# A change to a kernel

A Trainium2 kernel in Tile. Each change is traced through the code before it is run; then its result is given, and at the end why.

## The inputs

From the reference program:

~~~python
D_MODEL = 1024
BATCH = 1
SEQ = 256
DEPTH = 2
F32 = jnp.float32
GRID_W = 64
CTX_LEN = 256
EPS = 1e-6
LRU_WIDTH = D_MODEL // 2
LRU_BLOCKS = 8
LRU_BLOCK = LRU_WIDTH // LRU_BLOCKS
LRU_C = 8.0
CONV_W = 4
CONV_PAD = (2, 1)
GLA_HEADS = 4
GLA_DK = 64
GLA_DV = 128
GLA_KEY = GLA_HEADS * GLA_DK
GLA_VAL = GLA_HEADS * GLA_DV
GLA_RANK = 16
GLA_TAU = 16.0
GLA_CHUNK = 64
MIX_WIDTH = LRU_WIDTH + GLA_VAL
EVEN_SPLITS = (LRU_WIDTH, LRU_WIDTH, GLA_KEY, GLA_KEY, GLA_VAL, GLA_VAL, GLA_RANK, GLA_RANK)
EVEN_IN = sum(EVEN_SPLITS)
ATT_HEADS = 8
KV_HEADS = 2
Q_PER_KV = ATT_HEADS // KV_HEADS
HEAD_DIM = 128
ROPE_THETA = 10000.0
Q_BLOCK = 128
QKV_SPLITS = (ATT_HEADS * HEAD_DIM, KV_HEADS * HEAD_DIM, KV_HEADS * HEAD_DIM)
QKV_WIDTH = sum(QKV_SPLITS)
N_GROUPS = 4
EXPERTS_PER_GROUP = 4
N_EXPERTS = N_GROUPS * EXPERTS_PER_GROUP
EXPERT_HIDDEN = 512
TOP_K = 2
kernel_name = "hybrid_rglru_gla_gqa_hmoe_dit"
~~~

## The kernel

This version passes the check below. Parts that the changes do not touch are left out, as marked.

~~~python
from contextlib import ExitStack
import numpy as np
import concourse.bass as bass
import concourse.tile as tile
from concourse import mybir
from concourse._compat import with_exitstack
from concourse.masks import make_identity
F32 = mybir.dt.float32
F32R = mybir.dt.float32r
BF16 = mybir.dt.bfloat16
I32 = mybir.dt.int32
AF = mybir.ActivationFunctionType
ALU = mybir.AluOpType
AX = mybir.AxisListType
PSUM = bass.MemoryType.PSUM
DRAM = bass.MemoryType.DRAM
P = 128
D = 1024
KD = D // P
NTOK = 512
EPS = 1e-6
NE = 16
FAR = 16384.0
HEADS = 4
CH = 64
GELU_C = 0.7978845608028654
ADA_PER = 3
N_TMP0 = 27
N_TMP1 = 22
N_ACC = 4
N_RAW = 5
N_SPLIT = 4
@with_exitstack
def backbone(ctx, tc, I, out, dbg=None):
    nc = tc.nc
    act, dve, pool, pe, sp = nc.scalar, nc.vector, nc.gpsimd, nc.tensor, nc.sync
    const = ctx.enter_context(tc.tile_pool(name="const", bufs=1))
    rt = ctx.enter_context(tc.tile_pool(name="rt", bufs=1))
    raw_p = ctx.enter_context(tc.tile_pool(name="raw", bufs=N_RAW))
    split_p = ctx.enter_context(tc.tile_pool(name="split", bufs=N_SPLIT))
    acc_p = ctx.enter_context(tc.tile_pool(name="acc", bufs=N_ACC, space=PSUM))
    aux_p = ctx.enter_context(tc.tile_pool(name="aux", bufs=3, space=PSUM))
    ada_p = ctx.enter_context(tc.tile_pool(name="ada", bufs=1, space=PSUM))
    dram = ctx.enter_context(tc.tile_pool(name="dram", bufs=1, space=DRAM))
    def D_(name, ap):
        if dbg is not None:
            dbg(name, ap)
    def acc():
        return acc_p.tile([P, 512], F32, tag="acc", name="acc")
    def aux():
        return aux_p.tile([P, 512], F32, tag="aux", name="aux")
    order, where = [], {}
    slots = [(raw_p, "raw")] * N_RAW
    def plan(key, src):
        where[key] = len(order)
        order.append((key, src))
    def plan_unit(name, w, b):
        for h in range(2):
            plan((name, b, h), w[b, :, h * 2048:(h + 1) * 2048])
    def ada_src(l, j, k):
        return I["w_ada"][l].rearrange("(p k) n -> p k n", k=KD)[:, k, j * 2048:(j + 1) * 2048]
    loaded = {}
    state = {"next": 0, "turn": 0}
    def feed(key):
        i = where[key]
        while state["next"] < min(len(order), i + len(slots)):
            k, src = order[state["next"]]
            pl, tag = slots[state["turn"] % len(slots)]
            r = pl.tile([P, 2048], F32, tag=tag, name="raw")
            sp.dma_start(r, src)
            loaded[k] = r
            state["next"] += 1
            state["turn"] += 1
        return loaded.pop(key)
# ... lines 75 to 90 left out
    def w13(n, l, e, h):
        w = I[("w1", "w3")[n]][l, e].rearrange("(p k) n -> p (k n)", k=KD)
        plan((n, l, e, h), w[:, h * 2048:(h + 1) * 2048])
    def w2_(l, e, h):
        w = I["w2"][l, e].rearrange("(p k) n -> p (k n)", k=4)
        plan((2, l, e, h), w[:, h * 2048:(h + 1) * 2048])
# ... lines 97 to 116 left out
    ident = const.tile([P, P], F32, name="ident")
    make_identity(nc, ident)
    cT = const.tile([P, KD, 32], F32, name="cT")
    pool.memset(cT, 0.0)
    cv = const.tile([P, KD, 2], F32, name="cv")
    sp.dma_start(cv, I["cvec"])
    ce = const.tile([P, KD, 2], F32, name="ce")
    act.activation(ce, cv, AF.Exp, scale=-1.0)
    dve.tensor_scalar(ce, ce, 1.0, None, op0=ALU.add)
    dve.reciprocal(ce, ce)
    dve.tensor_tensor(cT[:, :, 0:2], cv, ce, op=ALU.mult)
    half_neg = const.tile([P, 16], F32, name="half_neg")
    pool.memset(half_neg, -0.5)
    def rsqrt(dst, ssum, n, scale):
        v = const.tile([P, n], F32, tag="rs_v", name="rs_v", bufs=4)
        t = const.tile([P, n], F32, tag="rs_t", name="rs_t", bufs=4)
        dve.tensor_scalar(v, ssum, scale, EPS, op0=ALU.mult, op1=ALU.add)
        pool.tensor_tensor(dst, v, half_neg[:, 0:n], op=ALU.pow)
        dve.tensor_tensor(t, dst, dst, op=ALU.mult)
        dve.scalar_tensor_tensor(t, t, -0.5, v, op0=ALU.mult, op1=ALU.mult)
        dve.scalar_tensor_tensor(dst, t, 1.5, dst, op0=ALU.add, op1=ALU.mult)
    mods = {}
    ada_ps = {}
    def ada_step(l, j, k):
        if k == 0:
            ada_ps["ps"] = ada_p.tile([P, 512], F32, tag="ada", name="ada")
            m = const.tile([P, 512], F32, tag="mod", name=f"mod{l}{j}", bufs=5)
            pool.memset(m, 0.0)
            for i in range(2):
                pool.dma_start(m.rearrange("(c r) n -> c r n", r=32)[:, i, :], I["b_ada"][l, j])
            mods[l, j] = m
        ps, m = ada_ps["ps"], mods[l, j]
        r = feed(("ada", l, j, k))
        for c in range(4):
            pe.matmul(ps[32 * c:32 * c + 32, :], cT[:, k, :], r[:, c * 512:(c + 1) * 512],
                      start=(k == 0), stop=(k == KD - 1))
        if k == KD - 1:
            dve.tensor_tensor(m, ps, m, op=ALU.add)
    ada_todo = [(l, j, k) for l in range(2) for j in range(3) for k in range(KD)]
    def ada_go(n):
        for _ in range(min(n, len(ada_todo))):
            ada_step(*ada_todo.pop(0))
    n1c = const.tile([P, 2, KD], F32, name="n1c")
    def ada_cols(l):
        ps = aux()
        for q in range(4):
            pe.transpose(ps[:, q * P:(q + 1) * P], mods[l, 0][:, q * P:(q + 1) * P], ident)
        v = ps.rearrange("p (q c r) -> p q c r", q=4, c=4)
        A1 = const.tile([P, KD, 2], F32, name=f"A1{l}")
        B1 = const.tile([P, KD, 2], F32, name=f"B1{l}")
        for h in range(2):
            n = n1c[:, l, 4 * h:4 * h + 4].unsqueeze(2).to_broadcast([P, 4, 2])
            dve.scalar_tensor_tensor(A1[:, 4 * h:4 * h + 4, :], v[:, :, 2 + h, 0:2], 1.0, n,
                                     op0=ALU.add, op1=ALU.mult)
            dve.tensor_copy(B1[:, 4 * h:4 * h + 4, :], v[:, :, h, 0:2])
        return A1, B1
    def rows(alloc, i, m, c):
        if i:
            t = alloc("modc")
            for cc in (c, c + 1):
                pool.dma_start(t[32 * cc:32 * cc + 1, :], m[32 * cc + i:32 * cc + i + 1, :])
            m = t
        out_ = []
        for h in range(2):
            b = alloc("row")
            pool.partition_broadcast(b, m[32 * (c + h):32 * (c + h) + 1, :])
            out_.append(b)
        return out_
    def scale2(alloc, l):
        n2 = alloc("n2")[0:64, :]
        pool.dma_start(n2, I["n2rows"][l])
        dve.scalar_tensor_tensor(n2, mods[l, 2][0:64, :], 1.0, n2, op0=ALU.add, op1=ALU.mult)
        return n2
    def split(src, on_act=True):
        hi = split_p.tile([P, 1024], F32R, tag="hi", name="whi")
        lo = split_p.tile([P, 1024], F32R, tag="lo", name="wlo")
        with tc.high_priority():
            if on_act:
                act.activation(hi, src, AF.Copy)
            else:
                dve.tensor_copy(hi, src)
            dve.tensor_tensor(lo, src, hi.bitcast(F32), op=ALU.subtract)
        return hi, lo
    def mm3(ps, a, b, first, last):
        pe.matmul(ps, a[0], b[0], start=first, stop=False)
        pe.matmul(ps, a[0], b[1], start=False, stop=False)
        pe.matmul(ps, a[1], b[0], start=False, stop=last)
    def unit_cols(name, b, hT, done, tokens_still, tiles=range(4), halves=(0, 1), after=None, on_act=True):
        hh, hl = hT
        pss = {m: acc() for m in tiles}
        for n, h in enumerate(halves):
            raw = feed((name, b, h))
            for q in range(2):
                wh, wl = split(raw[:, q * 1024:(q + 1) * 1024], on_act)
                for m in tiles:
                    for kk in range(2):
                        k = 4 * h + 2 * q + kk
                        first, last = n + q + kk == 0, n + q + kk == 3
                        tok = slice(m * P, (m + 1) * P)
                        if tokens_still:
                            w = [x[:, kk * 512:(kk + 1) * 512] for x in (wh, wl)]
                            mm3(pss[m], (hh[:, k, tok], hl[:, k, tok]), w, first, last)
                        else:
                            w = [x[:, kk * 512 + m * P:kk * 512 + (m + 1) * P] for x in (wh, wl)]
                            mm3(pss[m], w, (hh[:, k, :], hl[:, k, :]), first, last)
                    if n + q == 2:
                        done(m, pss[m])
            if after:
                after()
    xres = const.tile([P, 4, D], F32, name="xres")
    def norm_T(l, hp, tmp):
        ss = const.tile([P, 4], F32, name=f"ss1{l}")
        rs = const.tile([P, 4], F32, name=f"rs1{l}")
        hhi = hp.tile([P, KD, NTOK], F32R, tag="hhi", name="hhi")
        hlo = hp.tile([P, KD, NTOK], F32R, tag="hlo", name="hlo")
        for t in range(4):
            jk = split_p.tile([P, D], F32R, tag="hi", name="jk")
            act.activation(jk, xres[:, t, :], AF.Square, accum_out=ss[:, t:t + 1])
            rsqrt(rs[:, t:t + 1], ss[:, t:t + 1], 1, 1.0 / D)
        xn = []
        for t in range(4):
            x = xres[:, t, :] if l == 0 else hp.tile([P, D], F32, tag="x4", name=f"xn{t}", bufs=4)
            dve.tensor_scalar(x, xres[:, t, :], rs[:, t:t + 1], None, op0=ALU.mult)
            xn.append(x)
        if l == 0:
            ada_go(KD)
        A1, B1 = ada_cols(l)
        for k in range(KD):
            ps = aux()
            for t in range(4):
                pe.transpose(ps[:, t * P:(t + 1) * P], xn[t][:, k * P:(k + 1) * P], ident)
            xt = tmp("xt")
            act.activation(xt, ps, AF.Copy)
            for i, sl in ((1, slice(0, 256)), (0, slice(256, 512))):
                dve.tensor_scalar(xt[:, sl], xt[:, sl], A1[:, k, i:i + 1], B1[:, k, i:i + 1],
                                  op0=ALU.mult, op1=ALU.add)
            act.activation(hhi[:, k, :], xt, AF.Copy)
            dve.tensor_tensor(hlo[:, k, :], xt, hhi[:, k, :].bitcast(F32), op=ALU.subtract)
        return hhi, hlo
    rwt = rt.tile([P, 2, KD, 32], F32, name="rwt")
    rbt = rt.tile([P, 2, 20], F32, name="rbt")
    summer = rt.tile([P, 32], F32, name="summer")
    pri = rt.tile([P, 4], F32, name="pri")
    tri = rt.tile([P, 2, P], BF16, name="tri")
    iota = rt.tile([P, P], F32, name="iota")
    tid = rt.tile([P, 4], F32, name="tid")
    def load_router():
        pool.dma_start(rwt, I["rw"])
        pool.dma_start(rbt, I["rb"])
        pool.dma_start(summer, I["summer"])
        pool.dma_start(pri, I["pri"])
        pool.dma_start(iota, I["iota"])
        pool.dma_start(tid, I["tid"])
        pool.memset(tri, 1.0)
        pool.affine_select(tri[:, 0, :], tri[:, 0, :], pattern=[[1, P]], compare_op=ALU.is_gt, fill=0.0,
                           base=0, channel_multiplier=-1)
    h2d = {l: dram.tile([(4, 2)[l] * P, D], F32, name=f"h2d{l}") for l in range(2)}
    yd = {l: dram.tile([2 * (4, 2)[l] * P, D], F32, name=f"yd{l}") for l in range(2)}
    class Route:
        pass
    def route(l, NT, hp, tmp, stream, h2_of):
        R = Route()
        t0, NTK = 4 - NT, NT * P
        def st(name, *shape):
            return rt.tile([P, NT, *shape], F32, tag=name, name=name)
        n2 = scale2(tmp, l)
        A2, B2 = {}, {}
        pl = aux()
        for t in range(NT):
            i = stream(t)
            if i not in A2:
                A2[i] = rows(tmp, i, n2, 0)
                B2[i] = rows(tmp, i, mods[l, 1], 2)
        R.h2 = []
        for t in range(NT):
            i = stream(t)
            x = xres[:, t0 + t, :]
            ss, rs = (rt.tile([P, 1], F32, tag=f"r2{n}{t}", name="r2") for n in range(2))
            jk = split_p.tile([P, D], F32R, tag="hi", name="jk")
            act.activation(jk, x, AF.Square, accum_out=ss)
            rsqrt(rs, ss, 1, 1.0 / D)
            h2 = h2_of(t)
            R.h2.append(h2)
            hv = h2.rearrange("q (k p) -> q p k", k=KD)
            for n in range(2):
                a = tmp("xa2")
                dve.scalar_tensor_tensor(a, x[:, n * 512:(n + 1) * 512], rs, A2[i][n], op0=ALU.mult, op1=ALU.mult)
                dve.tensor_tensor(hv[:, n * 64:(n + 1) * 64, :], a.rearrange("q (p k) -> q p k", k=KD),
                                  B2[i][n].rearrange("q (p k) -> q p k", k=KD), op=ALU.add)
            if l == 0:
                sp.dma_start(h2d[l][t * P:(t + 1) * P, :], h2)
            for hf in range(2):
                ps = aux()
                for kk in range(4):
                    k = 4 * hf + kk
                    pe.transpose(ps[:, kk * P:(kk + 1) * P], h2[:, k * P:(k + 1) * P], ident)
                hT = tmp("h2T")
                act.activation(hT, ps, AF.Copy)
                for kk in range(4):
# ... lines 316 to 326 left out
        def bc(a, n=4):
            return a.to_broadcast([P, NT, n])
        def first_max(x, nm):
            m, eq, km, oh = st(nm + "m", 1), st(nm + "e", 4), st(nm + "k", 1), st(nm + "o", 4)
            dve.tensor_reduce(m, x, axis=AX.X, op=ALU.max)
            dve.tensor_tensor(eq, x, bc(m), op=ALU.is_equal)
            dve.tensor_tensor(eq, eq, pri3, op=ALU.mult)
            dve.tensor_reduce(km, eq, axis=AX.X, op=ALU.max)
            dve.tensor_tensor(oh, pri3, bc(km), op=ALU.is_equal)
            return m, oh
# ... lines 337 to 348 left out
        M = [st(f"M{k}", 4, 4) for k in range(2)]
# ... lines 350 to 353 left out
        M = [m.rearrange("p t g e -> p t (g e)") for m in M]
        Mb = rt.tile([P, NT, NE], BF16, tag="Mb", name="Mb")
# ... lines 356 to 372 left out
        cnt = rt.tile([P, 1], F32, tag="cnt", name="cnt")
        R.cnt = rt.tile([P, 1], I32, tag="cnti", name="cnti")
        dve.tensor_reduce(cnt, pp[:, 64:64 + NE], axis=AX.X, op=ALU.max)
        dve.tensor_copy(R.cnt, cnt)
        def prepare():
# ... lines 378 to 380 left out
            for k in range(2):
                dve.tensor_tensor(tp_, M[k], pos, op=ALU.mult)
                dve.tensor_reduce(R.pk[k], tp_, axis=AX.X, op=ALU.add)
                v = rt.tile([P, NT, 3, NE], F32, tag=f"vals{k}", name=f"vals{k}")
                row = rt.tile([P, NT], F32, tag=f"dst{k}", name=f"dst{k}")
# ... lines 386 to 389 left out
        def tables(base, nm, alloc):
# ... lines 391 to 397 left out
            w = rt.tile([P, NE], F32, tag=nm + "w", name=nm + "w")
            ix = rt.tile([P, 2 * NE], I32, tag=nm + "i", name=nm + "i")
            far = rt.tile([P, 2 * NE], F32, tag=nm + "f", name=nm + "f")
# ... lines 401 to 407 left out
    def gather(l, dst, idx):
        n = h2d[l].shape[0]
        pool.indirect_dma_start(out=dst, out_offset=None, in_=h2d[l],
                                in_offset=bass.IndirectOffsetOnAxis(ap=idx, axis=0),
                                bounds_check=n - 1, oob_is_err=False)
    def scatter(l, idx, src):
        n = yd[l].shape[0]
        pool.indirect_dma_start(out=yd[l], out_offset=bass.IndirectOffsetOnAxis(ap=idx, axis=0),
                                in_=src, in_offset=None, bounds_check=n - 1, oob_is_err=False)
    def spare(l, wk, d4, e, jx, jw):
        ci = wk.tile([P, 2], I32, tag="ci", name="ci")
        cw = wk.tile([P, 1], F32, tag="cw", name="cw")
# ... lines 420 to 432 left out
        he = wk.tile([P, 4, P], F32, tag="he", name="hev")
        for m in range(4):
# ... lines 435 to 442 left out
            sl = wk.tile([P, 512], F32, tag="sl", name="slv")
            act.activation(sl[:, 0:P], ps[:, 0:P], AF.Silu)
            dve.tensor_tensor(he[:, m, :], sl[:, 0:P], ps[:, P:2 * P], op=ALU.mult)
        ps = aux()
        for k in range(4):
            pe.transpose(ps[:, k * P:(k + 1) * P], he[:, k, :], ident)
        hT = wk.tile([P, 512], F32, tag="sl", name="hTv")
        act.activation(hT, ps, AF.Copy)
        y = d4("yv")
        for m in range(4):
            wt = d4("wv")
            src = I["w2"][l, bass.ds(e, 1)].rearrange("o (k p) n -> (o p) k n", p=P)
            sp.dma_start(wt.rearrange("p (k n) -> p k n", k=4), src[:, :, m * 256:(m + 1) * 256])
            ps = aux()
            for k in range(4):
                pe.matmul(ps[:, 0:256], hT[:, k * P:(k + 1) * P], wt[:, k * 256:(k + 1) * 256],
                          start=(k == 0), stop=(k == 3))
            act.activation(y[:, m * 256:(m + 1) * 256], ps[:, 0:256], AF.Copy, scale=cw)
        scatter(l, ci[:, 1:2], y)
    for t in range(4):
        src = I["ctx"] if t < 2 else I["x"]
        sp.dma_start(xres[:, t, :], src[(t % 2) * P:(t % 2 + 1) * P, :])
    pa = ExitStack()
    hp = pa.enter_context(tc.tile_pool(name="hp", bufs=1))
    tp = pa.enter_context(tc.tile_pool(name="tp", bufs=N_TMP0))
    def tmp(name="t"):
        return tp.tile([P, 512], F32, tag="t", name=name)
    pool.dma_start(n1c, I["n1c"])
    pcol = const.tile([P, 4, 12], F32, name="pcol")
    pool.dma_start(pcol, I["pcol"])
    bd = {}
    for d in range(2):
        for g in range(2):
            bd[g, d] = tmp(f"bd{g}{d}")
            pool.dma_start(bd[g, d], I["bd"][g, d])
    hT = norm_T(0, hp, tmp)
    hb = const.tile([P, 4, 4], F32, name="hb")
    dve.tensor_scalar(hb, pcol[:, :, 5:9], 0.5, None, op0=ALU.mult)
    lam = pcol[:, :, 9:11]
    sp4, nsp4, e_, w_, w2s, s_ = (const.tile([P, 4, 2], F32, name=f"lam{n}") for n in range(6))
    act.activation(e_, lam, AF.Abs)
# ... lines 484 to 498 left out
    xa = hp.tile([P, 4, 518], F32, tag="xa", name="xa")
    for o in (0, 1, 258, 259, 260, 517):
        pool.memset(xa[:, :, o:o + 1], 0.0)
    def take_xa(m, ps):
        v = xa[:, m, :].rearrange("p (s n) -> p s n", s=2)
        act.activation(v[:, :, 2:258], ps.rearrange("p (s n) -> p s n", s=2), AF.Copy)
        um = tmp(f"u{m}")
        u3 = um.rearrange("p (s n) -> p s n", s=2)
        dve.tensor_scalar(u3, v[:, :, 0:256], pcol[:, m, 0:1], pcol[:, m, 4:5], op0=ALU.mult, op1=ALU.add)
        for j in range(1, 4):
            dve.scalar_tensor_tensor(u3, v[:, :, j:j + 256], pcol[:, m, j:j + 1], u3,
                                     op0=ALU.mult, op1=ALU.add)
        u[m] = um
    def lru(d):
        A, B, Q = {}, {}, {}
        for m in range(4):
            blk = slice(m * P, (m + 1) * P)
            pr, pi = aux(), aux()
            pe.matmul(pr, bd[0, d][:, blk], u[m], start=True, stop=True)
            pe.matmul(pi, bd[1, d][:, blk], u[m], start=True, stop=True)
            th, a, b, q = tmp("th"), tmp("a"), tmp("b"), tmp("q")
            act.activation(th, pr, AF.Tanh, scale=0.5, bias=hb[:, m, d:d + 1])
            act.activation(b, pi, AF.Tanh, scale=0.5, bias=hb[:, m, 2 + d:3 + d])
            act.activation(a, th, AF.Exp, scale=nsp4[:, m, d:d + 1], bias=nsp4[:, m, d:d + 1])
            act.activation(th, th, AF.Tanh, scale=sp4[:, m, d:d + 1], bias=sp4[:, m, d:d + 1])
            dve.scalar_tensor_tensor(b, b, 1.0, u[m], op0=ALU.add, op1=ALU.mult)
            pool.tensor_tensor(q, a, a, op=ALU.mult)
            dve.scalar_tensor_tensor(q, q, 1.0, th, op0=ALU.add, op1=ALU.mult)
            A[m], B[m], Q[m] = a, b, q
        for m in range(4):
            act.activation(Q[m], Q[m], AF.Sqrt, scale=0.25)
        for m in range(4):
            a, b = A[m], B[m]
            pool.tensor_tensor(b, b, Q[m], op=ALU.mult)
            h = tmp("h")
            if d == 0:
                dve.tensor_tensor_scan(h, a, b, 0.0, op0=ALU.mult, op1=ALU.add)
                hsum[m] = h
            else:
                for s, init in ((0, 0.0), (256, h[:, 0:1])):
                    sl = slice(s, s + 256)
                    dve.tensor_tensor_scan(h[:, sl][:, ::-1], a[:, sl][:, ::-1], b[:, sl][:, ::-1],
                                           init, op0=ALU.mult, op1=ALU.add)
                pool.tensor_tensor(hsum[m], hsum[m], h, op=ALU.add)
    unit_cols("w_in", 0, hT, take_xa, False)
    gbc = const.tile([P, 2, 2], F32, name="gbc")
    pool.dma_start(gbc, I["gbc"])
    gnb = const.tile([P, P], F32, name="gnb")
    pool.dma_start(gnb, I["gnb"])
    msk = const.tile([P, 2, P], I32, name="msk")
    pool.dma_start(msk, I["gmask"])
    wlr = hp.tile([P, KD, 32], F32, name="wlr")
    pool.dma_start(wlr, I["w_lr"])
    lru(0)
    qk = {}
    def take_qk(m, ps):
        qk[m] = tmp(f"qk{m}")
        with tc.high_priority():
            act.activation(qk[m], ps, AF.Copy)
    unit_cols("w_in", 1, hT, take_qk, False, after=lambda: ada_go(ADA_PER))
    lru(1)
    wg4 = tmp("wg4")
    pool.dma_start(wg4, I["wg4"])
    plr = aux()
    for kk in range(2):
        for c in range(4):
            k = 2 * c + kk
            hf = tmp("hf")
            dve.tensor_tensor(hf, hT[0][:, k, :].bitcast(F32), hT[1][:, k, :].bitcast(F32), op=ALU.add)
            pe.matmul(plr[32 * c:32 * c + 32, :], wlr[:, k, :], hf, start=(kk == 0), stop=(kk == 1))
    lrp = tmp("lrp")
    act.activation(lrp, plr, AF.Copy)
    v_ = {}
    def take_v(m, ps):
        v_[m] = tmp(f"v{m}")
        with tc.high_priority():
            act.activation(v_[m], ps, AF.Copy)
    unit_cols("w_in", 2, hT, take_v, True, after=lambda: ada_go(ADA_PER))
    g_, qg, kg, kdT, dec = {}, {}, {}, {}, {}
    for d in range(2):
# ... lines 579 to 581 left out
        for ct in range(2):
            pz = aux()
            pe.matmul(pz, wg4[:, d * 256 + ct * P:d * 256 + (ct + 1) * P], lrp, start=True, stop=True)
            az, mz = tmp("az"), tmp("mz")
            bias = gbc[:, d, ct:ct + 1]
# ... lines 587 to 594 left out
    for d in range(2):
        for ct in range(2):
# ... lines 597 to 604 left out
            dc = const.tile([P, 8], F32, name=f"dec{d}{ct}")
# ... lines 606 to 616 left out
    S = {}
# ... lines 618 to 640 left out
    def take_r(m, ps):
        th = tmp("rth")
        act.activation(th, ps, AF.Tanh, scale=0.5)
        dve.scalar_tensor_tensor(th, th, 1.0, ps, op0=ALU.add, op1=ALU.mult)
        th3 = th.rearrange("p (h e) -> p h e", h=4)
        dve.scalar_tensor_tensor(th3, th3, 0.5, gnb.unsqueeze(1).to_broadcast([P, 4, P]),
                                 op0=ALU.mult, op1=ALU.mult)
        sg[m] = th
    unit_cols("w_in", 3, hT, take_r, True, after=lambda: ada_go(ADA_PER))
    oss = const.tile([P, 16], F32, name="oss")
    ors = const.tile([P, 16], F32, name="ors")
# ... lines 652 to 693 left out
    mhi = hp.tile([P, KD, NTOK], F32R, tag="hhi", name="mhi")
    mlo = hp.tile([P, KD, NTOK], F32R, tag="hlo", name="mlo")
# ... lines 696 to 705 left out
    def take_ga(m, ps):
        x2, x3 = tmp("ga2"), tmp("ga3")
        act.activation(x2, ps, AF.Square)
        dve.tensor_scalar(x2, x2, 0.044715, 1.0, op0=ALU.mult, op1=ALU.add)
        dve.tensor_tensor(x3, x2, ps, op=ALU.mult)
        act.activation(x3, x3, AF.Tanh, scale=GELU_C)
        dve.scalar_tensor_tensor(x3, x3, 1.0, ps, op0=ALU.add, op1=ALU.mult)
        dve.scalar_tensor_tensor(x3, x3, 0.5, hsum[m], op0=ALU.mult, op1=ALU.mult)
        ya[m] = x3
    unit_cols("w_in", 4, hT, take_ga, False, after=lambda: ada_go(ADA_PER))
    for b in range(4):
        ps = aux()
        for t in range(4):
            pe.transpose(ps[:, t * P:(t + 1) * P], yb[t][:, b * P:(b + 1) * P], ident)
        act.activation(mhi[:, 4 + b, :], ps, AF.Copy)
        dve.tensor_tensor(mlo[:, 4 + b, :], ps, mhi[:, 4 + b, :].bitcast(F32), op=ALU.subtract)
# ... lines 722 to 728 left out
    g1 = [rows(tmp, i, mods[0, 1], 0) for i in range(2)]
    for n in range(2):
        def add_res(t, ps, n=n):
            y = tmp("y")
            sl = slice(n * 512, (n + 1) * 512)
            dve.tensor_tensor(y, ps, g1[int(t < 2)][n], op=ALU.mult)
            dve.tensor_tensor(xres[:, t, sl], xres[:, t, sl], y, op=ALU.add)
        unit_cols("w_out", n, (mhi, mlo), add_res, True, halves=(1, 0),
                  after=lambda n=n: ada_go(ADA_PER if n == 0 else 0))
    for t in range(4):
        D_(f"x1{t}", xres[:, t, :])
    h2x = {}
    def h2_of(t):
        if t % 2 == 0:
            h2x[t // 2] = hp.tile([P, 2, D], F32, tag="xa", name="h2x")
        return h2x[t // 2][:, t % 2, :]
    R = route(0, 4, hp, tmp, lambda t: int(t < 2), h2_of)
    R.prepare()
    ix, wgt = R.tables(0, "t0", tmp)
    ada_go(100)
    pa.close()
    pm = ExitStack()
    wk = pm.enter_context(tc.tile_pool(name="wk", bufs=2))
    def d4(name):
        return wk.tile([P, D], F32, tag="d4", name=name, bufs=5)
# ... lines 754 to 760 left out
    def prep_x(e):
# ... lines 762 to 765 left out
        xh = wk.tile([P, KD, P], F32R, tag="xh", name="xh")
        xl = wk.tile([P, KD, P], F32R, tag="xl", name="xl")
# ... lines 768 to 776 left out
    def hidden(e, n, h):
        if h == 0:
            hs[e, n] = acc()
        raw = feed((n, 0, e, h))
        xh, xl = xs[e]
        for q in range(2):
            wh, wl = split(raw[:, q * 1024:(q + 1) * 1024])
            for kk in range(2):
                k = 4 * h + 2 * q + kk
                mm3(hs[e, n], (xh[:, k, :], xl[:, k, :]), [x[:, kk * 512:(kk + 1) * 512] for x in (wh, wl)],
                    k == 0, k == KD - 1)
# ... lines 788 to 790 left out
    for e in range(NE):
        hidden(e, 0, 1)
        sl = wk.tile([P, 512], F32, tag="sl", name="sl")
# ... lines 794 to 796 left out
        he = wk.tile([P, 4, P], F32, tag="he", name="he")
        dve.tensor_tensor(he.rearrange("q k p -> q p k"), sl.rearrange("q (p k) -> q p k", k=4),
                          hs[e, 1].rearrange("q (p k) -> q p k", k=4), op=ALU.mult)
        ps = aux()
        for k in range(4):
            pe.transpose(ps[:, k * P:(k + 1) * P], he[:, k, :], ident)
        hh = wk.tile([P, 512], F32R, tag="hh", name="hh")
        hl = wk.tile([P, 512], F32R, tag="hl", name="hl")
        act.activation(hh, ps, AF.Copy)
        dve.tensor_tensor(hl, ps, hh.bitcast(F32), op=ALU.subtract)
        if e + 1 < NE:
            hidden(e + 1, 0, 0)
        py = [acc(), acc()]
# ... lines 810 to 824 left out
    def rowt(name):
        return wk.tile([P, 512], F32, tag="g2", name=name, bufs=4)
    g2 = [rows(rowt, i, mods[0, 2], 2) for i in range(2)]
    def add_moe(l, d4, t, NT, g2):
        ya, yb = d4("ya"), d4("yb")
        for k, y in ((0, ya), (1, yb)):
            act.dma_start(y, yd[l][(k * NT + t) * P:(k * NT + t + 1) * P, :])
        dve.tensor_tensor(ya, ya, yb, op=ALU.add)
        for n in range(2):
            sl = slice(n * 512, (n + 1) * 512)
            x = xres[:, 4 - NT + t, sl]
            dve.tensor_tensor(ya[:, sl], ya[:, sl], g2[n], op=ALU.mult)
            dve.tensor_tensor(x, x, ya[:, sl], op=ALU.add)
    for t in range(4):
        add_moe(0, d4, t, 4, g2[int(t < 2)])
    pm.close()
    for t in range(4):
        D_(f"x2{t}", xres[:, t, :])
    pb = ExitStack()
    hp1 = pb.enter_context(tc.tile_pool(name="hp1", bufs=1))
    tp1 = pb.enter_context(tc.tile_pool(name="tp1", bufs=N_TMP1))
    def tmp1(name="t"):
        return tp1.tile([P, 512], F32, tag="t", name=name)
    rope = hp1.tile([P, 2, 2, 64], F32, name="rope")
    pool.dma_start(rope, I["rope"])
    qkn = hp1.tile([P, 2, P], F32, name="qkn")
    pool.dma_start(qkn, I["qkn"])
    hT = norm_T(1, hp1, tmp1)
    def heads(raw, w, n, t):
        hs_ = hp1.tile([P, n], F32, tag="hs", name="hs", bufs=4)
        rs = hp1.tile([P, n], F32, tag="hr", name="hr", bufs=4)
        jk = hp1.tile([P, P], F32, tag="jk", name="jk", bufs=2)
# ... lines 857 to 881 left out
    def take_kv(t, ps):
        r = tmp1("kv")
        act.activation(r, ps, AF.Copy)
        vv[t] = r[:, 256:512]
        z = heads(r, 1, 2, t)
        pt = aux()
        for g in range(2):
            pe.transpose(pt[:, g * P:(g + 1) * P], z[:, g * P:(g + 1) * P], ident)
        for g in range(2):
            act.activation(kT[g][:, t * P:(t + 1) * P], pt[:, g * P:(g + 1) * P], AF.Copy)
    unit_cols("w_qkv", 2, hT, take_kv, True)
    qT = {}
    def take_q(b):
        def f(t, ps):
            r = tmp1("q")
            act.activation(r, ps, AF.Copy)
            z = heads(r, 0, 4, t)
            pt = aux()
            for h in range(4):
                pe.transpose(pt[:, h * P:(h + 1) * P], z[:, h * P:(h + 1) * P], ident)
            qT[b, t] = tmp1("qT")
            act.activation(qT[b, t], pt, AF.Copy)
        return f
    for b in range(2):
        unit_cols("w_qkv", b, hT, take_q(b), True, (2, 3))
    ohi = hp1.tile([P, KD, 256], F32R, tag="hhi", name="ohi")
    olo = hp1.tile([P, KD, 256], F32R, tag="hlo", name="olo")
    SC = float(P) ** -0.5
    for h in range(8):
        b, g = h // 4, h // 4
        pT = {}
        for t in (2, 3):
            ps = acc()
            pe.matmul(ps, qT[b, t][:, (h % 4) * P:(h % 4 + 1) * P], kT[g], start=True, stop=True)
            mx = hp1.tile([P, 1], F32, tag="mx", name="mx", bufs=4)
            sm = hp1.tile([P, 1], F32, tag="sm", name="sm", bufs=4)
            dve.tensor_reduce(mx, ps, axis=AX.X, op=ALU.max)
            dve.tensor_scalar(mx, mx, -SC, None, op0=ALU.mult)
            p = tmp1("p")
            act.activation(p, ps, AF.Exp, scale=SC, bias=mx, accum_out=sm)
            dve.reciprocal(sm, sm)
            dve.tensor_scalar(p, p, sm, None, op0=ALU.mult)
            pt = aux()
            for k in range(4):
                pe.transpose(pt[:, k * P:(k + 1) * P], p[:, k * P:(k + 1) * P], ident)
            for k in range(2):
                if t == 2:
                    pT[k] = tmp1("pT")
                dst = pT[k].rearrange("p (k n) -> p k n", k=2)[:, :, (t - 2) * P:(t - 1) * P]
                act.activation(dst, pt[:, k * 256:(k + 1) * 256].rearrange("p (k n) -> p k n", k=2), AF.Copy)
# ... lines 932 to 937 left out
    g1 = rows(tmp1, 0, mods[1, 1], 0)
    for n in range(2):
        def add_res1(t, ps, n=n):
            y = tmp1("y")
            x = xres[:, 2 + t, n * 512:(n + 1) * 512]
            dve.tensor_tensor(y, ps, g1[n], op=ALU.mult)
            dve.tensor_tensor(x, x, y, op=ALU.add)
        unit_cols("w_o", n, (ohi, olo), add_res1, True, (0, 1))
    R = route(1, 2, hp1, tmp1, lambda t: 0, lambda t: xres[:, t, :])
    pb.close()
    pm = ExitStack()
    wk = pm.enter_context(tc.tile_pool(name="wk1", bufs=2))
    HC = P // 2
    def d4b(name):
        return wk.tile([P, D], F32, tag="d4", name=name, bufs=5)
    def rowt1(name):
        return wk.tile([P, 512], F32, tag="g2", name=name, bufs=2)
    g2 = rows(rowt1, 0, mods[1, 2], 2)
    rv = nc.values_load(R.cnt[0:1, 0:1], min_val=0, max_val=2 * P)
    with tc.If(rv > HC):
# ... lines 958 to 964 left out
        for base in range(HC, 2 * P, P):
            jx, jw = R.tables(base, "tv", d4b)
            with tc.For_i(0, NE, 1) as e:
                spare(1, wk, d4b, e, jx, jw)
        for t in range(2):
            add_moe(1, d4b, t, 2, g2)
    mt = rt.tile([P, 2, NE], F32, name="mt")
    pm_ = rt.tile([P, 2, NE], F32, name="pm_")
    wt = rt.tile([P, 2, NE], F32, name="wt")
    tw = rt.tile([P, 2, NE], F32, name="tw")
# ... lines 975 to 977 left out
    OH, CT = [], {}
    for t in range(2):
        oh = wk.tile([P, NE, HC], F32, name=f"OH{t}", bufs=1)
# ... lines 981 to 988 left out
    def gather_pair(p):
        x = wk.tile([P, KD, P], F32, tag="xT", name="xT")
        for hf in range(2):
            ps = ada_p.tile([P, 512], F32, tag="ada", name="gat")
# ... lines 993 to 1003 left out
    OW = []
    for t in range(2):
        ow = wk.tile([P, NE, HC], F32, name=f"OW{t}", bufs=1)
        pool.tensor_tensor(ow, OH[t], wt[:, t, :].unsqueeze(2).to_broadcast([P, NE, HC]), op=ALU.mult)
        OW.append(ow)
    def both(ps, p, lhsT, raws, sl, first, last):
        for o in range(2):
            pe.matmul(ps[o * HC:(o + 1) * HC, :], lhsT[:, o * HC:(o + 1) * HC], raws[o][:, sl], start=first, stop=last)
    for p in range(NE // 2):
# ... lines 1013 to 1021 left out
        sl = wk.tile([P, 512], F32, tag="sl", name="sl")
        act.activation(sl, ps_[0], AF.Silu)
        he = wk.tile([P, 4, P], F32, tag="he", name="he")
        dve.tensor_tensor(he.rearrange("q k p -> q p k"), sl.rearrange("q (p k) -> q p k", k=4),
                          ps_[1].rearrange("q (p k) -> q p k", k=4), op=ALU.mult)
        ps = ada_p.tile([P, 512], F32, tag="ada", name="heT")
        for k in range(4):
            pe.transpose(ps[:, k * P:(k + 1) * P], he[:, k, :], ident)
        hT_ = wk.tile([P, 512], F32, tag="hT", name="hT")
        act.activation(hT_, ps, AF.Copy)
        ps = ada_p.tile([P, 512], F32, tag="ada", name="cT")
        for t in range(2):
            pe.transpose(ps[:, t * P:(t + 1) * P], OW[t][:, 2 * p:2 * p + 2, :].rearrange("p e s -> p (e s)"), ident)
        ct_ = wk.tile([P, 256], F32, tag="ct", name="ct")
        act.activation(ct_, ps[:, 0:256], AF.Copy)
        py = [aux(), aux()]
# ... lines 1038 to 1044 left out
        y = wk.tile([P, D], F32, tag="y", name="y")
# ... lines 1046 to 1051 left out
    for t in range(2):
        for n in range(2):
            sl = slice(n * 512, (n + 1) * 512)
            y = wk.tile([P, 512], F32, tag="sl", name="yo")
            x = xres[:, 2 + t, sl]
            dve.tensor_tensor(y, total[t][n], g2[n], op=ALU.mult)
            dve.tensor_tensor(x, x, y, op=ALU.add)
            sp.dma_start(out[0, t * P:(t + 1) * P, sl], x)
    pm.close()
_OUT_SHAPE = (1, 256, 1024)
def _layout(i):
    f = {}
    f["x"] = i["x"].reshape(256, D)
    f["ctx"] = i["ctx"].reshape(256, D)
    f["cvec"] = np.stack([i["c"].reshape(P, KD), i["c_ctx"].reshape(P, KD)], axis=-1)
    f["w_ada"] = i["w_ada"]
    f["b_ada"] = i["b_ada"].reshape(2, 3, 4, 512)
    f["n1c"] = i["norm1"].reshape(2, KD, P).transpose(2, 0, 1)
    n2 = np.zeros((2, 64, 512), np.float32)
    for c in range(2):
        for s in range(2):
            n2[:, 32 * c + s] = i["norm2"][:, c * 512:(c + 1) * 512]
    f["n2rows"] = n2
    def units(w, cols):
        w = w.reshape(KD, P, -1).transpose(1, 0, 2)
        return np.stack([w[:, :, c:c + 512].reshape(P, KD * 512) for c in cols])
    w = i["ev_w_in"][0]
    f["w_in"] = units(w, (0, 1024, 1536, 2048, 512))
    f["w_lr"] = w.reshape(KD, P, -1).transpose(1, 0, 2)[:, :, 2560:2592]
    f["w_out"] = units(i["ev_w_out"][0], (0, 512))
    f["w_qkv"] = units(i["od_w_qkv"][0], (0, 512, 1024))
    f["w_o"] = units(i["od_w_o"][0], (0, 512))
    fr = np.float32(10000.0) ** (-np.arange(32, dtype=np.float32) / np.float32(32))
    tt = np.arange(256)
    ang = np.concatenate([(tt // 64).astype(np.float32)[:, None] * fr, (tt % 64).astype(np.float32)[:, None] * fr], 1)
    f["rope"] = np.stack([np.cos(ang), np.sin(ang)], 1).astype(np.float32).reshape(2, P, 2, 64).transpose(1, 0, 2, 3)
    qk = np.concatenate([i["od_q_norm"], i["od_k_norm"]])
    f["qkn"] = np.broadcast_to(qk[None], (P, 2, P))
    pc = np.zeros((P, 4, 12), np.float32)
    rows = [*i["ev_conv_w"][0], i["ev_conv_b"][0], *i["ev_lru_ba"][0], *i["ev_lru_bi"][0], *i["ev_lru_lam"][0]]
    for n, r in enumerate(rows):
        pc[:, :, n] = r.reshape(4, P).T
    f["pcol"] = pc
    f["gbc"] = i["ev_gla_bg"][0].reshape(2, 2, P).transpose(2, 0, 1)
    wg = np.zeros((P, 2, 256), np.float32)
    for c in range(4):
        for d in range(2):
# ... lines 1099 to 1101 left out
    bd = np.zeros((2, 2, P, 4, P), np.float32)
# ... lines 1103 to 1108 left out
    same = j // CH == q // CH
    f["gmask"] = np.stack([same & (j <= q), same & (j >= q)], axis=1).astype(np.int32)
    rw = np.zeros((2, P, KD, 32), np.float32)
# ... lines 1112 to 1114 left out
    rb = np.concatenate([i["moe_bg"], i["moe_be"]], axis=1)
    f["rb"] = np.broadcast_to(rb[None], (P, 2, 20))
    f["summer"] = np.tile(np.eye(32, dtype=np.float32), (4, 1))
# ... lines 1118 to 1123 left out
def kernel(**inputs):
    import concourse.bacc as bacc
    from concourse.bass_utils import run_bass_kernel_spmd
    feeds = _layout({k: np.asarray(v) for k, v in inputs.items()})
    nc = bacc.Bacc("TRN2", target_bir_lowering=False, num_devices=1)
    aps = {k: nc.dram_tensor(f"in_{k}_dram", v.shape, mybir.dt.from_np(v.dtype), kind="ExternalInput").ap()
           for k, v in feeds.items()}
    out = nc.dram_tensor("out_0_dram", _OUT_SHAPE, F32, kind="ExternalOutput").ap()
    with tile.TileContext(nc) as tc:
        backbone(tc, aps, out)
    r = run_bass_kernel_spmd(nc, [{f"in_{k}_dram": v for k, v in feeds.items()}], core_ids=[0])
    return r.results[0]["out_0_dram"]
~~~

## The check

Each version is built for the chip and then run in the instruction-level simulator with its race detector on. The run must end, and the outputs must be finite and agree with the reference within bounds. A version can fail by a data race, a semaphore race, a deadlock, NaN or inf, wrong values, a read of memory that it has not written, or a refusal by the build. The simulator fills memory that was never written with NaN and refuses most reads of bytes that still belong to an earlier tile. Tile gives a tile its slot at its first write; tiles of one tag take their slots in the order in which the code first writes them, while other ready work may be reordered; a deadlock over slots is found when the kernel is built.

## Change 1, to the kernel above

~~~diff
--- before.py
+++ after.py
@@ -116,15 +116,21 @@
                 w2_(1, e + o, h)
     ident = const.tile([P, P], F32, name="ident")
     make_identity(nc, ident)
-    cT = const.tile([P, KD, 32], F32, name="cT")
-    pool.memset(cT, 0.0)
     cv = const.tile([P, KD, 2], F32, name="cv")
     sp.dma_start(cv, I["cvec"])
+    n1c = const.tile([P, 2, KD], F32, name="n1c")
+    sp.dma_start(n1c, I["n1c"])
+    mod = const.tile([P, 512], F32, name="mod")
+    sp.dma_start(mod, I["bada"])
+    cT = const.tile([P, 6, KD, 32], F32, name="cT")
+    pool.memset(cT, 0.0)
     ce = const.tile([P, KD, 2], F32, name="ce")
     act.activation(ce, cv, AF.Exp, scale=-1.0)
     dve.tensor_scalar(ce, ce, 1.0, None, op0=ALU.add)
     dve.reciprocal(ce, ce)
-    dve.tensor_tensor(cT[:, :, 0:2], cv, ce, op=ALU.mult)
+    dve.tensor_tensor(ce, cv, ce, op=ALU.mult)
+    for b in range(6):
+        pool.tensor_copy(cT[:, b, :, 2 * b:2 * b + 2], ce)
     half_neg = const.tile([P, 16], F32, name="half_neg")
     pool.memset(half_neg, -0.5)
     def rsqrt(dst, ssum, n, scale):
@@ -135,57 +141,49 @@
         dve.tensor_tensor(t, dst, dst, op=ALU.mult)
         dve.scalar_tensor_tensor(t, t, -0.5, v, op0=ALU.mult, op1=ALU.mult)
         dve.scalar_tensor_tensor(dst, t, 1.5, dst, op0=ALU.add, op1=ALU.mult)
-    mods = {}
     ada_ps = {}
     def ada_step(l, j, k):
         if k == 0:
             ada_ps["ps"] = ada_p.tile([P, 512], F32, tag="ada", name="ada")
-            m = const.tile([P, 512], F32, tag="mod", name=f"mod{l}{j}", bufs=5)
-            pool.memset(m, 0.0)
-            for i in range(2):
-                pool.dma_start(m.rearrange("(c r) n -> c r n", r=32)[:, i, :], I["b_ada"][l, j])
-            mods[l, j] = m
-        ps, m = ada_ps["ps"], mods[l, j]
+        ps, b = ada_ps["ps"], 3 * l + j
         r = feed(("ada", l, j, k))
         for c in range(4):
-            pe.matmul(ps[32 * c:32 * c + 32, :], cT[:, k, :], r[:, c * 512:(c + 1) * 512],
+            pe.matmul(ps[32 * c:32 * c + 32, :], cT[:, b, k, :], r[:, c * 512:(c + 1) * 512],
                       start=(k == 0), stop=(k == KD - 1))
         if k == KD - 1:
-            dve.tensor_tensor(m, ps, m, op=ALU.add)
+            dve.tensor_tensor(mod, ps, mod, op=ALU.add)
     ada_todo = [(l, j, k) for l in range(2) for j in range(3) for k in range(KD)]
     def ada_go(n):
         for _ in range(min(n, len(ada_todo))):
             ada_step(*ada_todo.pop(0))
-    n1c = const.tile([P, 2, KD], F32, name="n1c")
     def ada_cols(l):
         ps = aux()
         for q in range(4):
-            pe.transpose(ps[:, q * P:(q + 1) * P], mods[l, 0][:, q * P:(q + 1) * P], ident)
+            pe.transpose(ps[:, q * P:(q + 1) * P], mod[:, q * P:(q + 1) * P], ident)
         v = ps.rearrange("p (q c r) -> p q c r", q=4, c=4)
+        r0 = 6 * l
         A1 = const.tile([P, KD, 2], F32, name=f"A1{l}")
         B1 = const.tile([P, KD, 2], F32, name=f"B1{l}")
         for h in range(2):
             n = n1c[:, l, 4 * h:4 * h + 4].unsqueeze(2).to_broadcast([P, 4, 2])
-            dve.scalar_tensor_tensor(A1[:, 4 * h:4 * h + 4, :], v[:, :, 2 + h, 0:2], 1.0, n,
+            dve.scalar_tensor_tensor(A1[:, 4 * h:4 * h + 4, :], v[:, :, 2 + h, r0:r0 + 2], 1.0, n,
                                      op0=ALU.add, op1=ALU.mult)
-            dve.tensor_copy(B1[:, 4 * h:4 * h + 4, :], v[:, :, h, 0:2])
+            dve.tensor_copy(B1[:, 4 * h:4 * h + 4, :], v[:, :, h, r0:r0 + 2])
         return A1, B1
-    def rows(alloc, i, m, c):
-        if i:
-            t = alloc("modc")
-            for cc in (c, c + 1):
-                pool.dma_start(t[32 * cc:32 * cc + 1, :], m[32 * cc + i:32 * cc + i + 1, :])
-            m = t
+    def rows(alloc, i, b, m, c):
+        t = alloc("modc")
+        pool.dma_start(t.rearrange("(c r) n -> c r n", r=32)[c:c + 2, 0, :],
+                       m.rearrange("(c r) n -> c r n", r=32)[c:c + 2, 2 * b + i, :])
         out_ = []
         for h in range(2):
-            b = alloc("row")
-            pool.partition_broadcast(b, m[32 * (c + h):32 * (c + h) + 1, :])
-            out_.append(b)
+            r = alloc("row")
+            pool.partition_broadcast(r, t[32 * (c + h):32 * (c + h) + 1, :])
+            out_.append(r)
         return out_
     def scale2(alloc, l):
-        n2 = alloc("n2")[0:64, :]
-        pool.dma_start(n2, I["n2rows"][l])
-        dve.scalar_tensor_tensor(n2, mods[l, 2][0:64, :], 1.0, n2, op0=ALU.add, op1=ALU.mult)
+        n2 = alloc("n2")
+        sp.dma_start(n2, I["n2rows"][l])
+        dve.scalar_tensor_tensor(n2, mod, 1.0, n2, op0=ALU.add, op1=ALU.mult)
         return n2
     def split(src, on_act=True):
         hi = split_p.tile([P, 1024], F32R, tag="hi", name="whi")
@@ -238,15 +236,18 @@
             x = xres[:, t, :] if l == 0 else hp.tile([P, D], F32, tag="x4", name=f"xn{t}", bufs=4)
             dve.tensor_scalar(x, xres[:, t, :], rs[:, t:t + 1], None, op0=ALU.mult)
             xn.append(x)
-        if l == 0:
-            ada_go(KD)
-        A1, B1 = ada_cols(l)
+        xts = []
         for k in range(KD):
             ps = aux()
             for t in range(4):
                 pe.transpose(ps[:, t * P:(t + 1) * P], xn[t][:, k * P:(k + 1) * P], ident)
             xt = tmp("xt")
             act.activation(xt, ps, AF.Copy)
+            xts.append(xt)
+        if l == 0:
+            ada_go(KD)
+        A1, B1 = ada_cols(l)
+        for k, xt in enumerate(xts):
             for i, sl in ((1, slice(0, 256)), (0, slice(256, 512))):
                 dve.tensor_scalar(xt[:, sl], xt[:, sl], A1[:, k, i:i + 1], B1[:, k, i:i + 1],
                                   op0=ALU.mult, op1=ALU.add)
@@ -261,12 +262,12 @@
     iota = rt.tile([P, P], F32, name="iota")
     tid = rt.tile([P, 4], F32, name="tid")
     def load_router():
-        pool.dma_start(rwt, I["rw"])
-        pool.dma_start(rbt, I["rb"])
-        pool.dma_start(summer, I["summer"])
-        pool.dma_start(pri, I["pri"])
-        pool.dma_start(iota, I["iota"])
-        pool.dma_start(tid, I["tid"])
+        sp.dma_start(rwt, I["rw"])
+        sp.dma_start(rbt, I["rb"])
+        sp.dma_start(summer, I["summer"])
+        sp.dma_start(pri, I["pri"])
+        sp.dma_start(iota, I["iota"])
+        sp.dma_start(tid, I["tid"])
         pool.memset(tri, 1.0)
         pool.affine_select(tri[:, 0, :], tri[:, 0, :], pattern=[[1, P]], compare_op=ALU.is_gt, fill=0.0,
                            base=0, channel_multiplier=-1)
@@ -285,8 +286,8 @@
         for t in range(NT):
             i = stream(t)
             if i not in A2:
-                A2[i] = rows(tmp, i, n2, 0)
-                B2[i] = rows(tmp, i, mods[l, 1], 2)
+                A2[i] = rows(tmp, i, 3 * l + 2, n2, 0)
+                B2[i] = rows(tmp, i, 3 * l + 1, mod, 2)
         R.h2 = []
         for t in range(NT):
             i = stream(t)
@@ -467,15 +468,14 @@
     tp = pa.enter_context(tc.tile_pool(name="tp", bufs=N_TMP0))
     def tmp(name="t"):
         return tp.tile([P, 512], F32, tag="t", name=name)
-    pool.dma_start(n1c, I["n1c"])
+    hT = norm_T(0, hp, tmp)
     pcol = const.tile([P, 4, 12], F32, name="pcol")
-    pool.dma_start(pcol, I["pcol"])
+    sp.dma_start(pcol, I["pcol"])
     bd = {}
     for d in range(2):
         for g in range(2):
             bd[g, d] = tmp(f"bd{g}{d}")
-            pool.dma_start(bd[g, d], I["bd"][g, d])
-    hT = norm_T(0, hp, tmp)
+            sp.dma_start(bd[g, d], I["bd"][g, d])
     hb = const.tile([P, 4, 4], F32, name="hb")
     dve.tensor_scalar(hb, pcol[:, :, 5:9], 0.5, None, op0=ALU.mult)
     lam = pcol[:, :, 9:11]
@@ -542,13 +542,13 @@
                 pool.tensor_tensor(hsum[m], hsum[m], h, op=ALU.add)
     unit_cols("w_in", 0, hT, take_xa, False)
     gbc = const.tile([P, 2, 2], F32, name="gbc")
-    pool.dma_start(gbc, I["gbc"])
+    sp.dma_start(gbc, I["gbc"])
     gnb = const.tile([P, P], F32, name="gnb")
-    pool.dma_start(gnb, I["gnb"])
+    sp.dma_start(gnb, I["gnb"])
     msk = const.tile([P, 2, P], I32, name="msk")
-    pool.dma_start(msk, I["gmask"])
+    sp.dma_start(msk, I["gmask"])
     wlr = hp.tile([P, KD, 32], F32, name="wlr")
-    pool.dma_start(wlr, I["w_lr"])
+    sp.dma_start(wlr, I["w_lr"])
     lru(0)
     qk = {}
     def take_qk(m, ps):
@@ -558,7 +558,7 @@
     unit_cols("w_in", 1, hT, take_qk, False, after=lambda: ada_go(ADA_PER))
     lru(1)
     wg4 = tmp("wg4")
-    pool.dma_start(wg4, I["wg4"])
+    sp.dma_start(wg4, I["wg4"])
     plr = aux()
     for kk in range(2):
         for c in range(4):
@@ -726,7 +726,7 @@
     for t in range(4):
         src = I["ctx"] if t < 2 else I["x"]
         pool.dma_start(xres[:, t, :], src[(t % 2) * P:(t % 2 + 1) * P, :])
-    g1 = [rows(tmp, i, mods[0, 1], 0) for i in range(2)]
+    g1 = [rows(tmp, i, 1, mod, 0) for i in range(2)]
     for n in range(2):
         def add_res(t, ps, n=n):
             y = tmp("y")
@@ -823,8 +823,8 @@
             act.activation(y[:, n * 512:(n + 1) * 512], py[n], AF.Copy, scale=wgt[:, e:e + 1])
         scatter(0, ix[:, NE + e:NE + e + 1], y)
     def rowt(name):
-        return wk.tile([P, 512], F32, tag="g2", name=name, bufs=4)
-    g2 = [rows(rowt, i, mods[0, 2], 2) for i in range(2)]
+        return wk.tile([P, 512], F32, tag="g2", name=name, bufs=5)
+    g2 = [rows(rowt, i, 2, mod, 2) for i in range(2)]
     def add_moe(l, d4, t, NT, g2):
         ya, yb = d4("ya"), d4("yb")
         for k, y in ((0, ya), (1, yb)):
@@ -935,7 +935,7 @@
                       start=(k == 0), stop=(k == 3))
         act.activation(ohi[:, h, :], po[:, 0:256], AF.Copy)
         dve.tensor_tensor(olo[:, h, :], po[:, 0:256], ohi[:, h, :].bitcast(F32), op=ALU.subtract)
-    g1 = rows(tmp1, 0, mods[1, 1], 0)
+    g1 = rows(tmp1, 0, 4, mod, 0)
     for n in range(2):
         def add_res1(t, ps, n=n):
             y = tmp1("y")
@@ -951,8 +951,8 @@
     def d4b(name):
         return wk.tile([P, D], F32, tag="d4", name=name, bufs=5)
     def rowt1(name):
-        return wk.tile([P, 512], F32, tag="g2", name=name, bufs=2)
-    g2 = rows(rowt1, 0, mods[1, 2], 2)
+        return wk.tile([P, 512], F32, tag="g2", name=name, bufs=3)
+    g2 = rows(rowt1, 0, 5, mod, 2)
     rv = nc.values_load(R.cnt[0:1, 0:1], min_val=0, max_val=2 * P)
     with tc.If(rv > HC):
         z = d4b("z")
@@ -1065,13 +1065,18 @@
     f["ctx"] = i["ctx"].reshape(256, D)
     f["cvec"] = np.stack([i["c"].reshape(P, KD), i["c_ctx"].reshape(P, KD)], axis=-1)
     f["w_ada"] = i["w_ada"]
-    f["b_ada"] = i["b_ada"].reshape(2, 3, 4, 512)
     f["n1c"] = i["norm1"].reshape(2, KD, P).transpose(2, 0, 1)
-    n2 = np.zeros((2, 64, 512), np.float32)
-    for c in range(2):
+    n2 = np.zeros((2, P, 512), np.float32)
+    ba = np.zeros((P, 512), np.float32)
+    for c in range(4):
         for s in range(2):
-            n2[:, 32 * c + s] = i["norm2"][:, c * 512:(c + 1) * 512]
+            for l in range(2):
+                if c < 2:
+                    n2[l, 32 * c + 2 * (3 * l + 2) + s] = i["norm2"][l, c * 512:(c + 1) * 512]
+                for j in range(3):
+                    ba[32 * c + 2 * (3 * l + j) + s] = i["b_ada"].reshape(2, 3, 4, 512)[l, j, c]
     f["n2rows"] = n2
+    f["bada"] = ba
     def units(w, cols):
         w = w.reshape(KD, P, -1).transpose(1, 0, 2)
         return np.stack([w[:, :, c:c + 512].reshape(P, KD * 512) for c in cols])
~~~

### Trace

1. The diff, in order.
- cT grows to [P,6,KD,32]. `n1c`, `mod` and `cv` load on sp, and pool copies silu(c) into six blocks.
- ada_step: one `mod` tile instead of tag "mod" with 5 bufs; the index is b = 3l+j.
- ada_cols reads `mod` at rows r0 = 6l. `rows` always stages through a "modc" tile by a two-row DMA. scale2 covers all 128 partitions.
- norm_T keeps eight `xt` tiles, and ada_go(KD) comes after the transposes.
- load_router, pcol, bd, gbc, gnb, msk, wlr and wg4 move to sp. norm_T(0) goes before pcol and bd.
- Callers of `rows` pass a block index. Tag "g2" gets 5 and 3 bufs.
- _layout: `n2rows` [2,128,512], new `bada` [128,512], `b_ada` dropped.

2. cT. `pool.memset(cT, 0.0)`, then `pool.tensor_copy(cT[:, b, :, 2 * b:2 * b + 2], ce)`. Both operands are [P,8,2], fp32 SBUF, so legal on GpSimd. b=0 fills columns 0:2, b=2 fills 4:6, b=5 fills 10:12 of 32. `ce` holds cv·ce from dve beforehand. Overwriting after the memset is a dependency on the same tile, which Tile tracks.

3. Does summing six blocks in one tile corrupt earlier blocks? For b=3 the lhsT `cT[:, b, k, :]` is nonzero only in columns 6 and 7, so in each group of 32 PSUM rows only rows 6 and 7 are nonzero. `start=(k == 0)` starts a fresh sum in each of the four quadrants c; all 128 rows are written. `dve.tensor_tensor(mod, ps, mod, op=ALU.add)` then adds exact zero to the other rows, provided the weights are finite. Each block receives its bias once, from `bada`. Earlier blocks keep their values.

4. Who writes mod first? `sp.dma_start(mod, I["bada"])` fills [128,512]. In _layout, row 32c+2(3l+j)+s gets b_ada[l,j,c] for both s; the highest is 96+11=107. Unfilled rows are zeros, so scale2 and the transposes of full `mod` read finite bytes.

5. Readers. ada_cols(0): r0=0, block 0; ada_cols(1): r0=6, block 3, which is l=1, j=0. Scale uses c=2+h and shift c=h, unchanged in meaning. The rows calls: g1 block 1, c=0; route(0) n2 block 2 and B2 block 1; g2 block 2, c=2; layer 1 uses 4, 5, 4 and g2 5. These match l=0 j=1, j=2 and l=1 j=1, j=2.

6. scale2: the norm2 row is at 32c+2(3l+2)+s for c<2. For l=1, c=1, s=0 that is 42; rows(…,0,5,n2,0) reads 32+10=42. The values agree. `n2` is now full [P,512], the same as `mod` and the array.

7. Are the blocks finished when read? ada_go counts: 8 in norm_T(0), then 6 each at w_in 1, 2, 3, 4, reaching 32, and 6 at w_out 0, reaching 38; ada_go(100) does 10. g1 needs step 16 and route(0) needs 24; both are done. Block 3 completes at 32; blocks 4 and 5 complete before pa.close(). Layer 1 finds everything.

8. Does the single `mod` create a new cycle? The adds for blocks 4 and 5 wait for the readers in g1 and route(0), which are earlier in the code and need no later raw tile. Feed loads up to i+4, so where each raw is used before the next one is fed, the newest takes the slot of i−1, already consumed in code order. A cycle is not likely.

9. The staging DMA: `t.rearrange("(c r) n -> c r n", r=32)[c:c + 2, 0, :]` has dim 0 of two entries stepping 32 partitions, and the source likewise at row 2b+i. The Trainium skill takes DMA partitions from dim 0 only; that is where the step lies. c=2 gives partitions 64 and 96. The broadcast reads `t[32 * (c + h)...]` for h=0,1: exactly the two rows written. No unwritten row of modc is touched.

10. Tag "g2", 5 bufs: modc, row, row, modc, row, row makes six tiles. The last row can use the first modc's slot, dead after two broadcasts; live are four rows and the second modc, 5. The old code had five tiles live in 4 slots. That resolves: add_moe for t=2,3 uses only g2[0] and could run first, freeing its rows, with ya0, ya1, ya2, ya3 and yb3 fitting five d4 slots. The new count needs no such reordering. rowt1: modc and two rows fit 3.

11. Tag "t". norm_T now holds eight xt, before bd's four tiles: 12 at most of 27, and eight of 22 in layer 1. Each aux tile is freed by its ACT copy, so three bufs suffice for eight transposes and then ada_cols. In route(0): n2, eight rows, one modc and short temporaries, well below 27. Parts of route, tables and the lines before g1 are left out; g1 adds only a transient modc for i=0.

12. xt arithmetic: the same tensor_scalar, copy and subtract follow, per k, via `enumerate(xts)`. For l=0 xn is xres in place, re-read from DRAM later as before.

13. Moves from pool to sp: can a cast be hidden there? The Trainium skill says casting DMAs are SWDGE only. pcol, rw, summer and n2rows are float32 by the printed lines; msk is I32 from `.astype(np.int32)`; rb, gbc and w_lr come from inputs. The dtypes of pri, iota, tid, gnb and wg4's final form are in left-out _layout lines or partly so; nothing printed shows a mismatch. None accumulates or is indirect.

14. Space: const loses 10 KiB of mod and 1 KiB of cT, and gains 2 and 6: net −3 KiB. g2 adds 2 KiB in wk or wk1, so the total does not rise. Name check: `mods` and `b_ada` have no printed reader left; n1c is defined before ada_cols; `r` and `b` in rows do not clash.

15. Races: mod is rewritten by dve while pool DMAs read it in rows, but both are accesses of a tracked tile, so Tile orders them. The riskiest new access is the strided two-row DMA out of the shared `mod`; the `[c:c + 2, 2 * b + i, :]` indexing with `bada`'s layout closes it. Remaining doubt is only in unseen dtypes and slot counts. The forecast is a pass.

Verdict before the run: it passes the check (chance of passing: 89 in 100).

### Result

The version passed the check.

## Why change 1 passed

A near version deadlocked:

~~~text
DeadlockException: Deadlock detected!
Tile raw_7965 (needed by I-7966, InstDMACopy from kernel.py::70) is waiting for a slot of tag 'raw' (without tag= or offset=, a tile's tag is its name) of pool 'raw' (bufs=5); all of that tag's slots are held by raw_7119, raw_7153, raw_7195, raw_7229, raw_7963.
Tile row_7445 (needed by I-7446, InstPartitionBroadcast from kernel.py::180) is waiting for a slot of tag 'g2' of pool 'wk1' (bufs=2); all of that tag's slots are held by modc_7441, row_7443.
If the tiles on a line above must be live at the same time, raise bufs= for their tag or give some of them another tag.
  line 1137, in kernel: with tile.TileContext(nc) as tc:
~~~

From that version to this one:

~~~diff
--- before.py
+++ after.py
@@ -824,5 +824,5 @@
         scatter(0, ix[:, NE + e:NE + e + 1], y)
     def rowt(name):
-        return wk.tile([P, 512], F32, tag="g2", name=name, bufs=4)
+        return wk.tile([P, 512], F32, tag="g2", name=name, bufs=5)
     g2 = [rows(rowt, i, 2, mod, 2) for i in range(2)]
     def add_moe(l, d4, t, NT, g2):
@@ -952,5 +952,5 @@
         return wk.tile([P, D], F32, tag="d4", name=name, bufs=5)
     def rowt1(name):
-        return wk.tile([P, 512], F32, tag="g2", name=name, bufs=2)
+        return wk.tile([P, 512], F32, tag="g2", name=name, bufs=3)
     g2 = rows(rowt1, 0, 5, mod, 2)
     rv = nc.values_load(R.cnt[0:1, 0:1], min_val=0, max_val=2 * P)
~~~

The place most open to breaking is the new staging in `rows`. Every call now allocates `modc`, then two `row` tiles, and both `pool.partition_broadcast` calls read `modc`. So `modc` stays live until the second row is written, and where the first row is still to be read then, all three tiles must hold slots at once. In the layer 1 call `g2 = rows(rowt1, 0, 5, mod, 2)` tag "g2" holds exactly those three, and `bufs=3` gives each a slot.

The near version kept `bufs=2`. Its message shows `modc_7441` and `row_7443` holding both slots of `wk1` while `row_7445`, needed by the second broadcast, waits for one. That broadcast is also `modc`'s last reader, and the `tc.If(rv > HC)` block, one unit to the scheduler, reads both rows, so nothing can free a slot. The wait on `raw_7965` is likely a consequence of this one.

Before the change, `rows` with i=0 allocated no `modc`, so two rows fitted `bufs=2`.

In `wk` the six tiles of tag "g2" have at most five live together, which `bufs=5` holds. The message does not name that pool. `bufs=4` there alone was not run.

The shared `mod` holds because `cT` is zero outside each block's two columns. The rule about a tile's slot comes from the section on the check and from the message.

On a chip. No chip run of this version is shown, and a pass in the simulator leaves that open.

The trace in hindsight. The forecast was right. Step 10 decided it: "modc and two rows fit 3" is the exact count whose lack of one slot deadlocked the near version. Its count for `wk`, five live of six tiles, also holds. The result settles, for the simulator, the open dtype doubts of step 13 and the slot counts of step 11, which rested partly on left-out lines. Step 15 named the two-row DMA as the riskiest access and left slot counts as a remaining doubt, although step 10 had already closed those of tag "g2".

To carry over. When a helper gains a staging tile from the same tag as its results, count that tile together with every result written from it, at every caller's pool, including callers that previously skipped the staging, and compare with each `bufs`.
